# A change to a kernel

A Trainium2 kernel in raw Bass. Each change is traced through the code before it is run; then its result is given, and at the end why.

## The inputs

From the reference program:

~~~python
D_MODEL = 1024
BATCH = 1
SEQ = 2048
DEPTH = 1
DEC_BATCH = 1
DEC_SEQ = 32
PAST_LEN = 4096
CHUNK = 64
Q_BLOCK = 2 * CHUNK
HEAD_DIM = 64
D_R = D_MODEL // 2
D_F = D_MODEL - D_R
D_MIX = D_R + D_F
RWKV_HEADS = D_R // HEAD_DIM
FOX_HEADS = D_F // HEAD_DIM
DECAY_LORA = 64
A_LORA = 64
G_LORA = 128
RWKV_COLS = 3 * D_R + DECAY_LORA + A_LORA + G_LORA
FOX_COLS = 3 * D_F + FOX_HEADS + D_F
IN_COLS = RWKV_COLS + FOX_COLS
SHIFT = 2
N_EXPERTS = 32
N_GROUPS = 4
EXPERTS_PER_GROUP = N_EXPERTS // N_GROUPS
TOP_K = 2
D_EXPERT = D_MODEL // 2
MOE_BLOCK = 128
ALPHA = (2 * DEPTH) ** 0.25
BETA = (8 * DEPTH) ** -0.25
FORGET_BIAS = 3.0
LN_EPS = 1e-5
GN_EPS = 64e-5
QK_EPS = 1e-6
SCALE = HEAD_DIM ** -0.5
kernel_name = 'hybrid_rwkv7_fox_grouped_moe_stream_step'
~~~

The reference program's inputs, by name, type and shape:

~~~text
x_prompt: float32 [1, 2048, 1024]
x_sample: float32 [1, 32, 1024]
cache_fox_k: float32 [1, 1, 4096, 8, 64]
cache_fox_v: float32 [1, 1, 4096, 8, 64]
cache_fox_logf: float32 [1, 1, 4096, 8]
state_rwkv: float32 [1, 1, 8, 64, 64]
state_rwkv_shift: float32 [1, 1, 1, 1792]
w_in: float32 [1, 1024, 3848]
rwkv_mu: float32 [1, 1792]
rwkv_w0: float32 [1, 512]
rwkv_w2: float32 [1, 64, 512]
rwkv_a0: float32 [1, 512]
rwkv_a2: float32 [1, 64, 512]
rwkv_g2: float32 [1, 128, 512]
rwkv_k_k: float32 [1, 512]
rwkv_k_a: float32 [1, 512]
rwkv_r_k: float32 [1, 8, 64]
rwkv_lnx_w: float32 [1, 512]
rwkv_lnx_b: float32 [1, 512]
fox_b_f: float32 [1, 8]
fox_q_g: float32 [1, 64]
fox_k_g: float32 [1, 64]
w_out: float32 [1, 1024, 1024]
ln1_g: float32 [1, 1024]
ln1_b: float32 [1, 1024]
ln2_g: float32 [1, 1024]
ln2_b: float32 [1, 1024]
router_w: float32 [1024, 32]
router_b: float32 [32]
moe_w1: float32 [1, 32, 1024, 512]
moe_w3: float32 [1, 32, 1024, 512]
moe_w2: float32 [1, 32, 512, 1024]
~~~

## The kernel

This version passes the check below. Parts that the changes do not touch are left out, as marked.

~~~python
from contextlib import ExitStack
import concourse.bass as bass
from concourse import mybir
F32 = mybir.dt.float32
I32 = mybir.dt.int32
U32 = mybir.dt.uint32
ALU = mybir.AluOpType
ACT = mybir.ActivationFunctionType
AX_X = mybir.AxisListType.X
P = 128
D = 1024
KD = D // P
SEQ = 2048
NEW = 32
PAST = 4096
NT = SEQ // P
TILES = NT + 1
ROWS = TILES * P
HEADS = 8
# ... lines 20 to 37 left out
DECAY = 0.6065306597126334
FAR = -1e30
class Steps:
    def __init__(self, sem, names, ahead=1):
        self.sem, self.names, self.ahead, self.at = sem, names, ahead, 0
        assert len(set(names)) == len(names)
    def begin(self, eng):
        eng.nop().then_inc(self.sem, self.ahead * len(self.names))
    def done(self, name):
        assert self.names[self.at % len(self.names)] == name, (self.names[self.at % len(self.names)], name)
        self.at += 1
        return self.sem, 1
    def after(self, name, t):
        return self.sem, (t + self.ahead) * len(self.names) + self.names.index(name) + 1
def hold(eng, sem):
    eng.sem_inc(sem, 1)
# ... lines 54 to 64 stand in the diff
        keep[name] = ctx.enter_context(nc.sbuf_tensor(name, shape, dt))
        return keep[name]
    ready = ctx.enter_context(nc.semaphore("constants_ready"))
    keep["constants_ready"] = ready
    ident, ones, upto, before, after = (sb(n, [P, P]) for n in ("ident", "ones", "upto", "before", "after"))
    halves, causal = sb("halves", [P, P]), sb("causal", [P, P])
# ... lines 71 to 73 left out
    sb("logits", [P, TILES, EXPERTS])
# ... lines 75 to 95 left out
            def step(ins):
                n[0] += 1
                ins.then_inc(ready, 1)
                return n[0]
# ... lines 100 to 117 left out
def fox_projection(nc, io, keep):
    with ExitStack() as ctx:
        def sb(name, shape, dt=F32):
            return ctx.enter_context(nc.sbuf_tensor(name, shape, dt))
        def sem(name):
            return ctx.enter_context(nc.semaphore(name))
        psum = [ctx.enter_context(nc.psum_tensor(f"fp{b}", [P, 512], F32)) for b in range(8)]
# ... lines 125 to 131 stand in the diff
        carry = sb("f_carry", [P, HEADS])
        fb = sb("f_fb", [P, 4, HEADS])
        qk = sb("f_qk", [P, 2, DG])
        sq = sb("f_sq", [P, 2, DG])
        ss = sb("f_ss", [P, 3, 2 * HEADS])
# ... lines 137 to 140 left out
        lf = sb("f_lf", [P, 2, HEADS])
        negc = sb("f_negc", [P, HEADS])
        qT = sb("f_qT", [P, 2, DG])
        kT = sb("f_kT", [P, 2, DG])
        cT = sb("f_cT", [HEADS, 2, P])
        weights_loaded = sem("f_weights_loaded")
        x_loaded = [sem(f"f_x_loaded{s}") for s in (0, 1)]
# ... lines 148 to 164 stand in the diff
                sp.dma_start(qg[:, :], io["fox_q_g"].broadcast_to([P, DH])).then_inc(weights_loaded, 16)
# ... lines 166 to 172 stand in the diff
                sp.dma_start(v_out, vn[0:rows, slot, :]).then_inc(stored[slot], 16)
                sp.dma_start(io["og"][bass.ds(dst_row, P), :], og[:, slot, :]).then_inc(stored[slot], 16)
                for kind, src in (("qT", qT), ("kT", kT)):
                    sp.dma_start(io[kind][:, :, bass.ds(dst_row, P)].rearrange("a p t -> p a t"),
                                 src[:, slot, :].rearrange("p (a t) -> p a t", a=PAIRS)).then_inc(stored[slot], 16)
                sp.dma_start(io["cT"][:, bass.ds(dst_row, P)], cT[:, slot, :]).then_inc(stored[slot], 16)
            def stores_of(t, slot):
# ... lines 180 to 259 stand in the diff
                eng.activation(fb[:, 3, :], fb[:, 2, :], ACT.Ln, bias=1.0).then_inc(*act.done("l"))
                for n, (name, bank) in enumerate((("q", Q), ("k", K))):
# ... lines 262 to 277 stand in the diff
            eng.memset(carry[:, :], 0.0).then_inc(carry_zeroed, 1)
            eng.wait_ge(carry_zeroed, 1)
            eng.wait_ge(weights_loaded, 64)
            eng.tensor_scalar(qg[:, :], qg[:, :], SCALE, None, ALU.mult).then_inc(carry_zeroed, 1)
            eng.wait_ge(carry_zeroed, 2)
            def tile(t, slot, j):
# ... lines 284 to 314 left out
                for n, (name, out, g) in enumerate((("q", qn[:, :], qg), ("k", kn[:, slot, :], kg))):
                    heads = out.rearrange("p (h d) -> p h d", d=DH)
                    rs = ss[:, 2, n * HEADS:(n + 1) * HEADS].unsqueeze(2).broadcast_to([P, HEADS, DH])
                    eng.tensor_tensor(heads, qk[:, n, :].rearrange("p (h d) -> p h d", d=DH), rs, ALU.mult)\
                       .then_inc(*dve.done(f"{name}1"))
# ... lines 320 to 329 stand in the diff
            eng.wait_ge(*dve.after("carry", NT - 1))
# ... lines 331 to 334 left out
def rwkv(nc, io, keep):
    with ExitStack() as ctx:
        def sb(name, shape, dt=F32):
            return ctx.enter_context(nc.sbuf_tensor(name, shape, dt))
        def sem(name):
            return ctx.enter_context(nc.semaphore(name))
        bank = [ctx.enter_context(nc.psum_tensor(f"rp{b}", [P, 512], F32)) for b in range(8)]
# ... lines 342 to 344 left out
        mu = sb("r_mu", [P, RCH])
# ... lines 346 to 348 left out
        xT = sb("r_xT", [P, KD, P])
        pr = sb("r_pr", [P, RCH, P + 1])
        last = sb("r_last", [P, RCH])
        xs = sb("r_xs", [P, RCH, P])
# ... lines 353 to 356 left out
        ld, a, g, kk, sq, nrm, kf, beta = (quad("r_" + n) for n in ("ld", "a", "g", "kk", "sq", "nrm", "kf", "beta"))
        cum = sb("r_cum", [P, PAIRS, P + 1])
        e1 = sb("r_e1", [P, PAIRS, P + 1])
        e2, bt, kt, bv = (quad("r_" + n) for n in ("e2", "bt", "kt", "bv"))
# ... lines 361 to 366 left out
        X = sb("r_X", [P, 2, PAIRS, P])
# ... lines 368 to 381 left out
        weights_loaded = sem("r_weights_loaded")
        x_loaded = [sem(f"r_x_loaded{s}") for s in (0, 1)]
        out_stored = [sem(f"r_out_stored{s}") for s in (0, 1)]
        masks_ready = sem("r_masks_ready")
        pad_zeroed = sem("r_pad_zeroed")
# ... lines 387 to 392 stand in the diff
        uses = [("zw", 2, "act", "ld"), ("za", 3, "act", "a"), ("zg", 4, "act", "g"), ("ss", 5, "act", "nrm"),
                ("vT", 6, "act", "vT"), ("bs", 7, "dve", "bv"), ("bT", 6, "act", "bT"), ("kT", 7, "act", "kT"),
# ... lines 395 to 405 left out
        uses += [("rhs0", 2, "act", "rhs0"), ("rhs1", 3, "dve", "rhs1"), ("sa0", 4, "act", "sa0"),
                 ("sa1", 5, "dve", "sa1"), ("y0", 6, "act", "y0"), ("y1", 7, "act", "y1"), ("st", 2, "dve", "st1"),
                 ("mean", 3, "dve", "yc"), ("var", 4, "dve", "var")]
        pe = Steps(sem("r_pe_steps"), [u[0] for u in uses])
        act = Steps(sem("r_act_steps"), ["th", "sg", "ld", "a", "g", "nrm", "e1", "e2", "emid", "vT", "bT", "kT"]
# ... lines 411 to 423 stand in the diff
        def emptied(step, t):
            i = [u[0] for u in uses].index(step)
# ... lines 426 to 435 left out
        def over(ap, n=P):
            return ap.unsqueeze(2).broadcast_to([P, ap.shape[1], n])
        block = ctx.enter_context(nc.Block())
        @block.sync
        def _(sp):
# ... lines 441 to 457 left out
            with sp.Fori(0, NT // 2 - 1) as j:
                for slot in (0, 1):
                    t = 2 * j + slot
                    sp.wait_ge(*ppe.after("xT1", t))
                    sp.dma_start(x[:, slot, :], io["x_prompt"][0, bass.ds((t + 2) * P, P), :])\
                      .then_inc(x_loaded[slot], 16)
                    store(t, slot)
            sp.wait_ge(pad_zeroed, 1)
# ... lines 466 to 472 stand in the diff
                store(NT - 1, 1)
# ... lines 474 to 483 left out
            sp.wait_ge(shift_dma, 48)
# ... lines 485 to 487 left out
# ... lines 488 to 493 stand in the diff
                    s = 1 << level
                    if n:
                        eng.wait_ge(prepared, n)
# ... lines 497 to 506 left out
# ... lines 507 to 530 stand in the diff
            ppe.begin(eng)
            eng.wait_ge(keep["constants_ready"], keep["constants"])
            eng.wait_ge(weights_loaded, 16 * 12)
            eng.wait_ge(prepared, MASKS)
            ident = keep["ident"][:, :]
            def project_x(u, slot, turn):
                eng.wait_ge(x_loaded[slot], 16 * (turn + 1))
                for half in (0, 1):
                    eng.wait_ge(*pact.after("vl"[half], u - 1))
                    for k in range(4):
                        mm = eng.transpose(bank[half][:, k * P:(k + 1) * P], x[:, slot, half * 4 + k:D:KD], ident)
                    mm.then_inc(*ppe.done(f"xT{half}"))
            def project(u, name):
                n = "rkvl".index(name)
                eng.wait_ge(*pact.after(("xT1", "xT1", "r", "k")[n], u))
                b = four(bank[n % 2])
                for f in range(4 if n < 3 else 2):
                    c = (4 * n + f) * P
                    for k in range(KD):
                        mm = eng.matmul(b[:, f, :], w[:, k, c:c + P], xT[:, k, :], start=(k == 0), stop=(k == KD - 1))
                mm.then_inc(*ppe.done(name))
            def half_of(e):
                return slice(e * DH, (e + 1) * DH)
            def tile(t, slot, j, following=True):
                def start(step):
                    eng.wait_ge(*emptied(step, t))
# ... lines 557 to 563 stand in the diff
# ... lines 564 to 571 left out
                for p in range(PAIRS):
# ... lines 573 to 578 stand in the diff
                eng.matmul(b[:, :], keep["halves"][:, :], sq[:, :, :].rearrange("p a t -> p (a t)"), start=True, stop=True)\
                   .then_inc(*pe.done("ss"))
                if following:
# ... lines 582 to 706 left out
        def _(eng):
            act.begin(eng)
            pact.begin(eng)
            def project_x(u):
                for half in (0, 1):
                    eng.wait_ge(*ppe.after(f"xT{half}", u))
                    eng.copy(xT[:, half * 4:half * 4 + 4, :], four(bank[half])).then_inc(*pact.done(f"xT{half}"))
# ... lines 714 to 730 stand in the diff
                    for p in range(PAIRS):
                        ins = eng.activation(dst[:, p, :], four(bank_of({"ld": "zw", "a": "za"}[name]))[:, p, :],
                                             ACT.Sigmoid, bias=par[:, n, p:p + 1])
                    ins.then_inc(*act.done(name))
# ... lines 735 to 787 left out
        def _(eng):
# ... lines 789 to 795 left out
            eng.tensor_copy(mask2[:, 0, :], keep["before"][:, :])
            eng.tensor_copy(mask2[:, 1, :], keep["upto"][:, :])
# ... lines 798 to 804 left out
            def chained(*step_t):
                eng.wait_ge(*dve.after(*step_t))
            def tt(name, out_, a_, b_, op, t):
                eng.tensor_tensor(out_, a_, b_, op).then_inc(*dve.done(name))
# ... lines 809 to 830 stand in the diff
                chained("kkr", t)
                tt("sq", sq[:, :, :], kk[:, :, :], kk[:, :, :], ALU.mult, t)
# ... lines 833 to 836 left out
                for p in range(PAIRS):
                    ins = eng.tensor_tensor_scan(out=cum[:, p, 1:P + 1], data0=keep["ones"][:, :], data1=ld[:, p, :],
# ... lines 839 to 841 left out
                eng.tensor_scalar(cm[:, 0, :], cum[:, :, DH], DECAY, None, ALU.mult).then_inc(*dve.done("mid"))
                eng.tensor_scalar(cm[:, 1, :], cum[:, :, DH], -DECAY, None, ALU.mult).then_inc(*dve.done("nmid"))
                eng.wait_ge(*act.after("nrm", t))
                eng.tensor_scalar(nrm[:, :, :], nrm[:, :, :], 1e-12, None, ALU.max).then_inc(*dve.done("nmax"))
# ... lines 846 to 927 left out
                eng.scalar_tensor_tensor(out=y[:, :, :], in0=four(bank_of("mean")), scalar=-1.0 / DH, in1=y[:, :, :],
                                         op0=ALU.mult, op1=ALU.add).then_inc(*dve.done("yc"))
# ... lines 930 to 961 left out
def fox_prompt(nc, io, keep):
    with ExitStack() as ctx:
        def sb(name, shape, dt=F32):
            return ctx.enter_context(nc.sbuf_tensor(name, shape, dt))
        def sem(name):
            return ctx.enter_context(nc.semaphore(name))
        logits = ctx.enter_context(nc.psum_tensor("a_logits", [P, SEQ], F32))
# ... lines 969 to 973 left out
        pr = sb("a_p", [P, 2, SEQ])
        pT = sb("a_pT", [P, 2, SEQ])
        nmax = sb("a_nmax", [P, 2])
# ... lines 977 to 981 left out
# ... lines 982 to 1003 stand in the diff
                return (act if owner[t, c] else dve).after(f"T{t}_{c}", h)
            t, c = all_quads[n - 2]
            return (act if owner[t, c] else dve).after(f"T{t}_{c}", h - 1)
# ... lines 1007 to 1023 left out
        def _(eng):
            pe.begin(eng)
            eng.wait_ge(v_loaded, 16)
            eng.wait_ge(ones_set, 1)
# ... lines 1028 to 1041 stand in the diff
                    for c in range(quads[t]):
                        n = all_quads.index((t, c))
# ... lines 1044 to 1063 left out
        def empty_quad(eng, copy, t, c, h):
            n = min(4, t + 1 - 4 * c) * P
            eng.wait_ge(*pe.after(f"T{t}_{c}", h))
            eng.wait_ge(*(pe.after(f"o{t - 2}", h) if t > 1 else pe.after(f"o{NT - 2 + t}", h - 1)))
            return copy(pT[:, t % 2, 4 * c * P:4 * c * P + n], turned[all_quads.index((t, c)) % 2][:, 0:n])
        @block.scalar
        def _(eng):
# ... lines 1071 to 1088 stand in the diff
        @block.vector
        def _(eng):
            dve.begin(eng)
            def head(h, e, j):
                for t in range(NT + 1):
                    if t < NT:
                        n = (t + 1) * P
# ... lines 1096 to 1102 stand in the diff
                        for c in range(quads[u]):
                            if not owner[u, c]:
                                empty_quad(eng, eng.tensor_copy, u, c, h).then_inc(*dve.done(f"T{u}_{c}"))
                        eng.wait_ge(*act.after(f"exp{u}", h))
# ... lines 1107 to 1115 left out
def fox_sample(nc, io, keep):
    CT = PAST // P
# ... lines 1118 to 1120 left out
        def sb(name, shape, dt=F32):
            return ctx.enter_context(nc.sbuf_tensor(name, shape, dt))
        def sem(name):
            return ctx.enter_context(nc.semaphore(name))
        bank = [ctx.enter_context(nc.psum_tensor(f"sp{b}", [P, 512], F32)) for b in range(8)]
# ... lines 1126 to 1128 left out
        negc = sb("c_negc", [HEADS, NEW])
        lf = sb("c_lf", [P, CT, HEADS])
        suffix = sb("c_suffix", [HEADS, CT, P])
        totals = sb("c_totals", [HEADS, CT])
        cum = sb("c_cum", [HEADS, CT + 1])
# ... lines 1134 to 1136 left out
        kT = sb("c_kT", [P, 2, DG])
        v = sb("c_v", [P, CT + 1, DG])
        logit = sb("c_logit", [P, 2, KEYS])
        nmax = sb("c_nmax", [P, 2])
# ... lines 1141 to 1306 left out
            eng.tensor_tensor_scan(out=cum[:, 1:CT + 1], data0=keep["ones"][0:HEADS, 0:CT], data1=totals[:, :],
                                   initial=0.0, op0=ALU.mult, op1=ALU.add).then_inc(tails, 1)
# ... lines 1309 to 1335 left out
    for half in (0, 1):
        ins = eng.bn_stats(stats[:, half, :], z[:, half * 512:(half + 1) * 512])
# ... lines 1338 to 1353 left out
        def sb(name, shape, dt=F32):
            return ctx.enter_context(nc.sbuf_tensor(name, shape, dt))
        def sem(name):
            return ctx.enter_context(nc.semaphore(name))
# ... lines 1358 to 1373 left out
        weights_loaded = sem("m_weights_loaded")
# ... lines 1375 to 1377 left out
        held = sem("m_held")
# ... lines 1379 to 1513 left out
        def sb(name, shape, dt=F32):
            return ctx.enter_context(nc.sbuf_tensor(name, shape, dt))
        def sem(name):
            return ctx.enter_context(nc.semaphore(name))
        before = [ctx.enter_context(nc.psum_tensor(f"t_before{s}", [P, 512], F32)) for s in (0, 1)]
        total = [ctx.enter_context(nc.psum_tensor(f"t_total{s}", [P, 512], F32)) for s in (0, 1)]
        rb = sb("t_rb", [P, EXPERTS])
        score, sel, selm, gm, both, rank, base = (sb("t_" + n, [P, TILES, EXPERTS]) for n in (
            "score", "sel", "selm", "gm", "both", "rank", "base"))
# ... lines 1523 to 1561 left out
            def over(ap, rest):
                return ap.unsqueeze(2).broadcast_to([P, TILES, rest])
# ... lines 1564 to 1617 left out
        def sb(name, shape, dt=F32):
            return ctx.enter_context(nc.sbuf_tensor(name, shape, dt))
        def sem(name):
            return ctx.enter_context(nc.semaphore(name))
# ... lines 1622 to 1648 left out
            at(eng.tensor_tensor_scan(out=end[:, :], data0=keep["ones"][:, 0:EXPERTS], data1=nb[:, :], initial=0.0,
                                      op0=ALU.mult, op1=ALU.add))
# ... lines 1651 to 1681 left out
            at(eng.tensor_tensor_scan(out=bf[:, :], data0=keep["ones"][0:1, 0:BLOCKS], data1=fresh[:, :], initial=0.0,
                                      op0=ALU.mult, op1=ALU.add))
# ... lines 1684 to 1702 left out
        def sb(name, shape, dt=F32):
            return ctx.enter_context(nc.sbuf_tensor(name, shape, dt))
        def sem(name):
            return ctx.enter_context(nc.semaphore(name))
# ... lines 1707 to 1716 left out
        xT = sb("e_xT", [P, 2, KD, P])
# ... lines 1718 to 1724 left out
        x_loaded = [sem(f"e_x_loaded{s}") for s in (0, 1)]
        stored = [sem(f"e_stored{s}") for s in (0, 1)]
        held, sp_held = sem("e_pool_held"), sem("e_sp_held")
        xpe = Steps(sem("e_x_pe_steps"), ["xT0", "xT1"], ahead=2)
        xact = Steps(sem("e_x_act_steps"), ["xT0"])
# ... lines 1730 to 1777 left out
            def turn_x(b, s, j):
                eng.wait_ge(x_loaded[s], 16 * (j + 1))
                for half in (0, 1):
                    eng.wait_ge(*(xdve.after("xT1", b - 1) if half else xact.after("xT0", b - 1)))
                    for k in range(4):
                        mm = eng.transpose(XT[half][:, k * P:(k + 1) * P], x[:, s, 4 * half + k:D:KD], ident)
                    mm.then_inc(*xpe.done(f"xT{half}"))
# ... lines 1785 to 1819 left out
            def copy_x(b, s):
                eng.wait_ge(*xpe.after("xT0", b))
                eng.wait_ge(*pe.after("h3", b - 1))
                eng.copy(xT[:, s, 0:4, :], XT[0][:, :].rearrange("p (k t) -> p k t", k=4)).then_inc(*xact.done("xT0"))
# ... lines 1824 to 1846 left out
            def copy_x(b, s):
                eng.wait_ge(*xpe.after("xT1", b))
                eng.wait_ge(*pe.after("h3", b - 1))
                eng.tensor_copy(xT[:, s, 4:8, :], XT[1][:, :].rearrange("p (k t) -> p k t", k=4))\
                   .then_inc(*xdve.done("xT1"))
# ... lines 1852 to 1871 left out
        def sb(name, shape, dt=F32):
            return ctx.enter_context(nc.sbuf_tensor(name, shape, dt))
        def sem(name):
            return ctx.enter_context(nc.semaphore(name))
# ... lines 1876 to 1882 left out
        weights_loaded = sem("z_weights_loaded")
# ... lines 1884 to 1886 left out
        held, pool_held = sem("z_held"), sem("z_pool_held")
# ... lines 1888 to 1932 left out
            def tile(t, s, j):
                eng.wait_ge(*dve.after("eps", t))
                eng.activation(std[:, :], mv[:, 2:3], ACT.Sqrt).then_inc(*act.done("std"))
# ... lines 1936 to 1960 left out
        keep = constants(nc, ctx)
# ... lines 1962 to 1991 left out
    arrays, io = {}, {}
# ... lines 1993 to 1995 left out
        io[name] = nc.dram_tensor(f"in_{name}", a.shape, mybir.dt.from_np(a.dtype), kind="ExternalInput").ap()
    for name, shape, _ in _OUTS:
        io[name] = nc.dram_tensor(f"out_{name}", shape, F32, kind="ExternalOutput").ap()
    for name, shape, dt in _SCRATCH:
        io[name] = nc.dram_tensor(f"scratch_{name}", shape, dt, kind="Internal").ap()
# ... lines 2001 to 2003 left out
~~~

## The check

Each version is built for the chip and then run in the instruction-level simulator with its race detector on. The run must end, and the outputs must be finite and agree with the reference within bounds. A version can fail by a data race, a semaphore race, a deadlock, NaN or inf, wrong values, a read of memory that it has not written, or a refusal by the build. The simulator fills memory that was never written with NaN and refuses most reads of bytes that still belong to an earlier tile.

## Change 1, to the kernel above

~~~diff
--- before.py
+++ after.py
@@ -54,11 +54,11 @@
 def begin_stores(eng, stored, per_tile=16):
     for s in stored:
         eng.sem_inc(s, per_tile)
-def over_tiles(eng, tile):
+def over_tiles(eng, tile, **last):
     with eng.Fori(0, NT // 2) as j:
         for slot in (0, 1):
             tile(2 * j + slot, slot, j)
-    tile(NT, 0, NT // 2)
+    tile(NT, 0, NT // 2, **last)
 def constants(nc, ctx):
     keep = {}
     def sb(name, shape, dt=F32):
@@ -125,7 +125,7 @@
         X, Q, K, V, G, S, T = psum[0:2], psum[2], psum[3], psum[4], psum[5], psum[6], psum[7]
         w = sb("f_w", [P, KD, FCOLS])
         x = sb("f_x", [P, 2, D])
-        xT = sb("f_xT", [P, KD, P])
+        xT = sb("f_xT", [P, 2, KD, P])
         bf = sb("f_bf", [P, HEADS])
         qg = sb("f_qg", [P, DH])
         kg = sb("f_kg", [P, DH])
@@ -148,17 +148,21 @@
         stored = [sem(f"f_stored{s}") for s in (0, 1)]
         pool_ready = sem("f_pool_ready")
         carry_zeroed = sem("f_carry_zeroed")
-        pe = Steps(sem("f_pe_steps"), ["xT0", "xT1", "f", "q", "k", "v", "g", "cum", "qT", "kT", "cT"])
-        act = Steps(sem("f_act_steps"), ["xT0", "xT1", "e", "l", "q", "k", "v", "g", "rms", "qT"])
+        xpe = Steps(sem("f_x_pe_steps"), ["xT0", "xT1"])
+        xact = Steps(sem("f_x_act_steps"), ["xT0", "xT1"])
+        pe = Steps(sem("f_pe_steps"), ["f", "q", "k", "cum", "v", "g", "qT", "cT", "kT"])
+        act = Steps(sem("f_act_steps"), ["e", "l", "q", "k", "rms", "v", "g", "qT"])
         dve = Steps(sem("f_dve_steps"), [
             "fb", "negabs", "logf", "negc", "carry", "sq0", "ss0", "sq1", "ss1", "mean", "rs",
-            "q1", "q2", "k1", "k2", "kT", "cT"])
+            "q1", "q2", "k1", "k2", "cT", "kT"])
         STORES = 7
         block = ctx.enter_context(nc.Block())
         w_rows = io["w_in"][0].rearrange("(p k) n -> p k n", k=KD)
         @block.sync
         def _(sp):
             begin_stores(sp, stored, 16 * STORES)
+            for slot in (0, 1):
+                sp.dma_start(x[:, slot, :], io["x_prompt"][0, slot * P:(slot + 1) * P, :]).then_inc(x_loaded[slot], 16)
             sp.dma_start(w[:, :, :], w_rows[:, :, RCOLS:]).then_inc(weights_loaded, 16)
             with nc.allow_non_contiguous_dma(reason="small rows for all partitions"):
                 sp.dma_start(bf[:, :], io["fox_b_f"].broadcast_to([P, HEADS])).then_inc(weights_loaded, 16)
@@ -166,7 +170,7 @@
                 sp.dma_start(kg[:, :], io["fox_k_g"].broadcast_to([P, DH])).then_inc(weights_loaded, 16)
             def stores(t, slot, rows, dst_row, k_out, v_out, lf_out):
                 sp.wait_ge(*act.after("qT", t))
-                sp.wait_ge(*dve.after("cT", t))
+                sp.wait_ge(*dve.after("kT", t))
                 with nc.allow_non_contiguous_dma(reason="rows of 8 gates"):
                     sp.dma_start(lf_out, lf[0:rows, slot, :]).then_inc(stored[slot], 16)
                 sp.dma_start(k_out, kn[0:rows, slot, :]).then_inc(stored[slot], 16)
@@ -180,80 +184,85 @@
                 at = t * P
                 stores(t, slot, P, at, io["p_k"][bass.ds(at, P), :], io["p_v"][bass.ds(at, P), :],
                        io["p_lf"][bass.ds(at, P), :])
-            sp.dma_start(x[:, 0, :], io["x_prompt"][0, 0:P, :]).then_inc(x_loaded[0], 16)
             with sp.Fori(0, NT // 2 - 1) as j:
                 for slot in (0, 1):
                     t = 2 * j + slot
-                    sp.wait_ge(*pe.after("xT1", t - 1))
-                    sp.dma_start(x[:, 1 - slot, :], io["x_prompt"][0, bass.ds((t + 1) * P, P), :]).then_inc(
-                        x_loaded[1 - slot], 16)
+                    sp.wait_ge(*xpe.after("xT1", t))
+                    sp.dma_start(x[:, slot, :], io["x_prompt"][0, bass.ds((t + 2) * P, P), :]).then_inc(
+                        x_loaded[slot], 16)
                     stores_of(t, slot)
-            t = NT - 2
-            sp.wait_ge(*pe.after("xT1", t - 1))
-            sp.dma_start(x[:, 1, :], io["x_prompt"][0, (t + 1) * P:(t + 2) * P, :]).then_inc(x_loaded[1], 16)
-            stores_of(t, 0)
             sp.wait_ge(pool_ready, 1)
             sp.dma_start(x[0:NEW, 0, :], io["x_sample"][0]).then_inc(x_loaded[0], 16)
+            stores_of(NT - 2, 0)
             stores_of(NT - 1, 1)
             stores(NT, 0, NEW, NT * P, io["s_k"], io["s_v"], io["s_lf"])
             sp.wait_ge(stored[0], 16 * STORES * (NT // 2 + 2))
             sp.wait_ge(stored[1], 16 * STORES * (NT // 2 + 1))
         @block.gpsimd
         def _(pool):
-            pool.wait_ge(*pe.after("xT1", NT - 2))
+            pool.wait_ge(*xpe.after("xT1", NT - 2))
             pool.memset(x[:, 0, :], 0.0).then_inc(pool_ready, 1)
         @block.tensor
         def _(eng):
+            xpe.begin(eng)
             pe.begin(eng)
             eng.wait_ge(keep["constants_ready"], keep["constants"])
-            eng.wait_ge(weights_loaded, 64)
-            def tile(t, slot, j):
-                eng.wait_ge(x_loaded[slot], 16 * (j + 1))
+            def turn_x(u, slot, turn):
+                eng.wait_ge(x_loaded[slot], 16 * (turn + 1))
                 for half in (0, 1):
-                    eng.wait_ge(*act.after(f"xT{half}", t - 1))
+                    eng.wait_ge(*xact.after(f"xT{half}", u - 1))
                     for k in range(4):
                         c = half * 4 + k
                         mm = eng.transpose(X[half][:, k * P:(k + 1) * P], x[:, slot, c:D:KD], keep["ident"][:, :])
-                    mm.then_inc(*pe.done(f"xT{half}"))
-                eng.wait_ge(*act.after("xT1", t))
+                    mm.then_inc(*xpe.done(f"xT{half}"))
+            def tile(t, slot, j, following=True):
+                eng.wait_ge(*xact.after("xT1", t))
                 for name, a, n, out, owner in (("f", 3 * DG, HEADS, S[:, 0:HEADS], (dve, "fb")),
                                                ("q", 0, DG, Q[:, :], (act, "q")),
                                                ("k", DG, DG, K[:, :], (act, "k")),
                                                ("v", 2 * DG, DG, V[:, :], (act, "v")),
                                                ("g", 3 * DG + HEADS, DG, G[:, :], (act, "g"))):
+                    if name == "g" and following:
+                        turn_x(t + 1, 1 - slot, j + slot)
                     if name == "f":
                         eng.wait_ge(*dve.after("cT", t - 1))
                     else:
                         eng.wait_ge(*owner[0].after(owner[1], t - 1))
                     for k in range(KD):
-                        mm = eng.matmul(out, xT[:, k, :], w[:, k, a:a + n], start=(k == 0), stop=(k == KD - 1))
+                        mm = eng.matmul(out, xT[:, slot, k, :], w[:, k, a:a + n], start=(k == 0), stop=(k == KD - 1))
                     mm.then_inc(*pe.done(name))
-                eng.wait_ge(*dve.after("logf", t))
-                eng.matmul(S[:, 8:16], keep["upto"][:, :], lf[:, slot, :], start=True, stop=True)
-                eng.matmul(S[:, 16:24], keep["ones"][:, :], lf[:, slot, :], start=True, stop=True)\
-                   .then_inc(*pe.done("cum"))
+                    if name == "k":
+                        eng.wait_ge(*dve.after("logf", t))
+                        eng.matmul(S[:, 8:16], keep["upto"][:, :], lf[:, slot, :], start=True, stop=True)
+                        eng.matmul(S[:, 16:24], keep["ones"][:, :], lf[:, slot, :], start=True, stop=True)\
+                           .then_inc(*pe.done("cum"))
                 eng.wait_ge(*dve.after("q2", t))
                 eng.wait_ge(*dve.after("kT", t - 1))
                 for a in range(PAIRS):
                     mm = eng.transpose(T[:, a * P:(a + 1) * P], qn[:, a * P:(a + 1) * P], keep["ident"][:, :])
                 mm.then_inc(*pe.done("qT"))
+                eng.wait_ge(*dve.after("negc", t))
+                eng.transpose(S[0:HEADS, 128:128 + P], negc[:, :], keep["ident"][:, :]).then_inc(*pe.done("cT"))
                 eng.wait_ge(*dve.after("k2", t))
                 eng.wait_ge(*act.after("qT", t))
                 for a in range(PAIRS):
                     mm = eng.transpose(T[:, a * P:(a + 1) * P], kn[:, slot, a * P:(a + 1) * P], keep["ident"][:, :])
                 mm.then_inc(*pe.done("kT"))
-                eng.wait_ge(*dve.after("negc", t))
-                eng.transpose(S[0:HEADS, 128:128 + P], negc[:, :], keep["ident"][:, :]).then_inc(*pe.done("cT"))
-            over_tiles(eng, tile)
+            turn_x(0, 0, 0)
+            eng.wait_ge(weights_loaded, 64)
+            over_tiles(eng, tile, following=False)
         @block.scalar
         def _(eng):
+            xact.begin(eng)
             act.begin(eng)
-            def tile(t, slot, j):
+            def copy_x(u, slot):
                 for half in (0, 1):
-                    eng.wait_ge(*pe.after(f"xT{half}", t))
-                    eng.wait_ge(*pe.after("g", t - 1))
-                    eng.copy(xT[:, half * 4:half * 4 + 4, :], X[half][:, :].rearrange("p (k t) -> p k t", k=4))\
-                       .then_inc(*act.done(f"xT{half}"))
+                    eng.wait_ge(*xpe.after(f"xT{half}", u))
+                    if not (isinstance(u, int) and u == 0):
+                        eng.wait_ge(*pe.after("g", u - 2))
+                    eng.copy(xT[:, slot, half * 4:half * 4 + 4, :], X[half][:, :].rearrange("p (k t) -> p k t", k=4))\
+                       .then_inc(*xact.done(f"xT{half}"))
+            def tile(t, slot, j, following=True):
                 eng.wait_ge(*dve.after("negabs", t))
                 eng.activation(fb[:, 2, :], fb[:, 1, :], ACT.Exp).then_inc(*act.done("e"))
                 eng.wait_ge(*act.after("e", t))
@@ -262,16 +271,19 @@
                     eng.wait_ge(*pe.after(name, t))
                     eng.wait_ge(*dve.after(f"{name}1", t - 1))
                     eng.copy(qk[:, n, :], bank[:, :]).then_inc(*act.done(name))
+                eng.wait_ge(*dve.after("mean", t))
+                eng.activation(ss[:, 1, :], ss[:, 0, :], ACT.Sqrt).then_inc(*act.done("rms"))
                 eng.wait_ge(stored[slot], 16 * STORES * (j + 1))
                 eng.wait_ge(*pe.after("v", t))
                 eng.copy(vn[:, slot, :], V[:, :]).then_inc(*act.done("v"))
+                if following:
+                    copy_x(t + 1, 1 - slot)
                 eng.wait_ge(*pe.after("g", t))
                 eng.activation(og[:, slot, :], G[:, :], ACT.Sigmoid).then_inc(*act.done("g"))
-                eng.wait_ge(*dve.after("mean", t))
-                eng.activation(ss[:, 1, :], ss[:, 0, :], ACT.Sqrt).then_inc(*act.done("rms"))
                 eng.wait_ge(*pe.after("qT", t))
                 eng.copy(qT[:, slot, :], T[:, :]).then_inc(*act.done("qT"))
-            over_tiles(eng, tile)
+            copy_x(0, 0)
+            over_tiles(eng, tile, following=False)
         @block.vector
         def _(eng):
             dve.begin(eng)
@@ -320,10 +332,10 @@
                     eng.wait_ge(*dve.after(f"{name}1", t))
                     eng.tensor_tensor(heads, heads, g[:, :].unsqueeze(1).broadcast_to([P, HEADS, DH]), ALU.mult)\
                        .then_inc(*dve.done(f"{name}2"))
+                eng.wait_ge(*pe.after("cT", t))
+                eng.tensor_copy(cT[:, slot, :], S[0:HEADS, 128:128 + P]).then_inc(*dve.done("cT"))
                 eng.wait_ge(*pe.after("kT", t))
                 eng.tensor_copy(kT[:, slot, :], T[:, :]).then_inc(*dve.done("kT"))
-                eng.wait_ge(*pe.after("cT", t))
-                eng.tensor_copy(cT[:, slot, :], S[0:HEADS, 128:128 + P]).then_inc(*dve.done("cT"))
             with eng.Fori(0, NT // 2) as j:
                 for slot in (0, 1):
                     tile(2 * j + slot, slot, j)
@@ -387,6 +399,7 @@
         prepared = sem("r_prepared")
         MASKS = 2 * LEVELS + 2
         cleared = sem("r_cleared")
+        pool_held = sem("r_pool_held")
         held = sem("r_held")
         state_pe, state_dve, state_dma = sem("r_state_pe"), sem("r_state_dve"), sem("r_state_dma")
         shift_dma = sem("r_shift_dma")
@@ -411,13 +424,14 @@
                     + [f"t{e}_{n}" for n in range(2, LEVELS + 1) for e in (0, 1)]
                     + ["rhs0", "sa0", "y0", "y1", "std"])
         dve = Steps(sem("r_dve_steps"), [
-            "head", "last", "diff", "mix", "xs", "kkr", "sq", "scan", "mid", "nmid", "nmax", "rn", "kk", "beta",
+            "kkr", "sq", "scan", "mid", "nmid", "nmax", "rn", "kk", "beta",
             "ka1", "ka2", "kf", "A", "R", "B", "K", "rk1", "rk2", "sbar", "bv"]
             + ["mab0", "x0_1", "mab1", "x1_1", "mrb0", "mrb1", "mk00", "mk01", "xT0_1", "xT1_1", "mk10", "mk11"]
             + [f"{k}{e}_{n}" for n in range(2, LEVELS + 1) for e in (0, 1) for k in ("xT", "x")
                if not (k == "x" and n == LEVELS)]
             + ["rhs1", "sa1", "st1", "st2", "yc", "ysq", "var", "rstd", "y1", "y2", "y3", "y4", "out"])
         pool = Steps(sem("r_pool_steps"), ["X", "XT"])
+        mix = Steps(sem("r_mix_steps"), ["head", "last", "diff", "mix", "xs"])
         ppe = Steps(sem("r_proj_pe_steps"), ["xT0", "xT1", "r", "k", "v", "l"])
         pact = Steps(sem("r_proj_act_steps"), ["xT0", "xT1", "r", "k", "v", "l"])
         engines = {"act": act, "dve": dve}
@@ -466,7 +480,7 @@
             sp.dma_start(x[0:NEW, 0, :], io["x_sample"][0]).then_inc(x_loaded[0], 16)
             store(NT - 2, 0)
             with nc.allow_non_contiguous_dma(reason="one frame, channels in rows"):
-                sp.wait_ge(*dve.after("last", NT - 1))
+                sp.wait_ge(*mix.after("last", NT - 1))
                 sp.dma_start(by_channel(io["p_shift"]), last[:, :]).then_inc(shift_dma, 16)
                 sp.wait_ge(shift_dma, 16)
                 sp.dma_start(last[:, :], by_channel(io["state_rwkv_shift"][0, 0])).then_inc(shift_dma, 16)
@@ -488,6 +502,7 @@
         @block.gpsimd
         def _(eng):
             pool.begin(eng)
+            mix.begin(eng)
             n = 0
             for turned in (0, 1):
                 for level in range(LEVELS):
@@ -507,24 +522,47 @@
                     eng.affine_select(out=cols, in_=cols, compare_op=ALU.is_ge, fill=0.0, base=low + s - 1,
                                       pattern=[[2 * s, nb], [0, s]], channel_multiplier=-1).then_inc(masks_ready, 2)
                     n += 1
+            def shift(u):
+                def step(name, ins):
+                    ins.then_inc(*mix.done(name))
+                    eng.wait_ge(*mix.after(name, u))
+                eng.wait_ge(*pact.after("l", u))
+                eng.wait_ge(*mix.after("xs", u - 1))
+                hold(eng, pool_held)
+                step("head", eng.tensor_copy(pr[:, :, 0:1], last[:, :].unsqueeze(2)))
+                hold(eng, pool_held)
+                step("last", eng.tensor_copy(last[:, :].unsqueeze(2), pr[:, :, P:P + 1]))
+                if not (isinstance(u, int) and u == 0):
+                    eng.wait_ge(*pe.after("vT", u - 1))
+                    eng.wait_ge(*dve.after("bv", u - 1))
+                step("diff", eng.tensor_tensor(xs[:, :, :], pr[:, :, 0:P], pr[:, :, 1:P + 1], ALU.subtract))
+                step("mix", eng.tensor_tensor(xs[:, :, :], xs[:, :, :], over(mu[:, :]), ALU.mult))
+                step("xs", eng.tensor_tensor(xs[:, :, :], xs[:, :, :], pr[:, :, 1:P + 1], ALU.add))
             def tile(t, slot, j):
                 eng.wait_ge(*pe.after(f"ut1_{LEVELS}", t - 1))
-                hold(eng, held)
+                hold(eng, pool_held)
                 eng.tensor_copy(X[:, :, :, :].rearrange("p e a t -> p (e a) t"),
                                 keep["ident"][:, :].unsqueeze(1).broadcast_to([P, HEADS, P]))\
                    .then_inc(*pool.done("X"))
                 eng.wait_ge(*pe.after("sa1", t - 1))
-                hold(eng, held)
+                hold(eng, pool_held)
                 eng.tensor_copy(XT[:, :, :, :].rearrange("p e a t -> p (e a) t"),
                                 keep["ident"][:, :].unsqueeze(1).broadcast_to([P, HEADS, P]))\
                    .then_inc(*pool.done("XT"))
+            eng.wait_ge(prepared, MASKS)
+            shift(0)
             with eng.Fori(0, NT // 2 - 1) as j:
                 for slot in (0, 1):
                     tile(2 * j + slot, slot, j)
+                    shift(2 * j + slot + 1)
+            tile(NT - 2, 0, NT // 2 - 1)
             eng.wait_ge(*ppe.after("xT1", NT - 2))
             eng.memset(x[:, 0, :], 0.0).then_inc(pad_zeroed, 1)
-            for t in (NT - 2, NT - 1, NT):
-                tile(t, t % 2, t // 2)
+            shift(NT - 1)
+            tile(NT - 1, 1, NT // 2 - 1)
+            eng.wait_ge(shift_dma, 32)
+            shift(NT)
+            tile(NT, 0, NT // 2)
         @block.tensor
         def _(eng):
             pe.begin(eng)
@@ -557,7 +595,6 @@
                     return bank_of(step)
                 if following:
                     project_x(t + 1, 1 - slot, j + slot)
-                    project(t + 1, "r")
                 b = four(start("zw"))
                 eng.wait_ge(*act.after("th", t))
                 for p in range(PAIRS):
@@ -573,6 +610,7 @@
                     mm = eng.matmul(b[:, p, :], g2[:, p * P:(p + 1) * P], sg[:, :], start=True, stop=True)
                 mm.then_inc(*pe.done("zg"))
                 if following:
+                    project(t + 1, "r")
                     project(t + 1, "k")
                 b = start("ss")
                 eng.wait_ge(*dve.after("sq", t))
@@ -714,17 +752,17 @@
             def project(u, name):
                 n = "rkvl".index(name)
                 eng.wait_ge(*ppe.after(name, u))
-                eng.wait_ge(*dve.after("xs", u - 1))
+                eng.wait_ge(*mix.after("xs", u - 1))
                 m = 4 if n < 3 else 2
                 eng.copy(pr[:, 4 * n:4 * n + m, 1:P + 1], four(bank[n % 2])[:, 0:m, :]).then_inc(*pact.done(name))
             def tile(t, slot, j, following=True):
-                if following:
-                    project_x(t + 1)
-                eng.wait_ge(*dve.after("xs", t))
+                eng.wait_ge(*mix.after("xs", t))
                 eng.wait_ge(*pe.after("zw", t - 1))
                 eng.activation(th[:, :], xs[0:LORA, 12, :], ACT.Tanh).then_inc(*act.done("th"))
                 eng.wait_ge(*pe.after("zg", t - 1))
                 eng.activation(sg[:, :], xs[:, 13, :], ACT.Sigmoid).then_inc(*act.done("sg"))
+                if following:
+                    project_x(t + 1)
                 for name, dst, n, readers in (("ld", ld, 0, "scan"), ("a", a, 1, "ka1")):
                     eng.wait_ge(*pe.after({"ld": "zw", "a": "za"}[name], t))
                     eng.wait_ge(*dve.after(readers, t - 1))
@@ -809,22 +847,7 @@
             def heads4(ap):
                 return ap.unsqueeze(1).broadcast_to([P, PAIRS, P])
             def tile(t, slot, j, final=False):
-                chained("last", t - 1)
-                chained("xs", t - 1)
-                if final:
-                    eng.wait_ge(shift_dma, 32)
-                eng.tensor_copy(pr[:, :, 0:1], last[:, :].unsqueeze(2)).then_inc(*dve.done("head"))
-                chained("head", t)
-                eng.wait_ge(*pact.after("l", t))
-                eng.tensor_copy(last[:, :].unsqueeze(2), pr[:, :, P:P + 1]).then_inc(*dve.done("last"))
-                eng.wait_ge(*pe.after("vT", t - 1))
-                chained("bv", t - 1)
-                tt("diff", xs[:, :, :], pr[:, :, 0:P], pr[:, :, 1:P + 1], ALU.subtract, t)
-                chained("diff", t)
-                tt("mix", xs[:, :, :], xs[:, :, :], over(mu[:, :]), ALU.mult, t)
-                chained("mix", t)
-                tt("xs", xs[:, :, :], xs[:, :, :], pr[:, :, 1:P + 1], ALU.add, t)
-                chained("xs", t)
+                eng.wait_ge(*mix.after("xs", t))
                 xr, xk, xv = xs[:, 0:4, :], xs[:, 4:8, :], xs[:, 8:12, :]
                 eng.wait_ge(*pe.after("bs", t - 1))
                 tt("kkr", kk[:, :, :], xk, over(par[:, 2, :]), ALU.mult, t)
@@ -982,22 +1005,29 @@
         ones_set = sem("a_ones_set")
         quads = [-(-(t + 1) // 4) for t in range(NT)]
         all_quads = [(t, c) for t in range(NT) for c in range(quads[t])]
-        owner = {tc: n % 2 for n, tc in enumerate(all_quads)}
+        owner = {(t, c): 2 * c < quads[t] for t, c in all_quads}
         pe_names, dve_names, act_names = [], [], []
         for t in range(NT + 1):
             if t < NT:
                 pe_names.append(f"s{t}")
                 dve_names.append(f"max{t}")
-                act_names.append(f"exp{t}")
             if t > 0:
                 for c in range(quads[t - 1]):
                     pe_names.append(f"T{t - 1}_{c}")
                     (act_names if owner[t - 1, c] else dve_names).append(f"T{t - 1}_{c}")
                 pe_names.append(f"o{t - 1}")
                 dve_names += [f"inv{t - 1}", f"o{t - 1}"]
+            if t < NT:
+                act_names.append(f"exp{t}")
         pe = Steps(sem("a_pe_steps"), pe_names)
         act = Steps(sem("a_act_steps"), act_names)
         dve = Steps(sem("a_dve_steps"), dve_names)
+        half = SEQ // 2
+        first_col = [half * (t % 2) if (t + 1) * P <= half else 0 for t in range(NT)]
+        def logits_read(t, h):
+            if t == 0:
+                return act.after(f"exp{NT - 1}", h - 1)
+            return act.after(f"exp{t - 2 if (t + 1) * P <= half else t - 1}", h)
         def emptied(n, h):
             if n >= 2:
                 t, c = all_quads[n - 2]
@@ -1028,14 +1058,15 @@
             def head(h, e, j):
                 eng.wait_ge(qk_loaded[e], 48 * (j + 1))
                 def scores(t):
-                    eng.wait_ge(*(act.after(f"exp{t - 1}", h) if t else act.after(f"exp{NT - 1}", h - 1)))
-                    n = (t + 1) * P
+                    if t != 1:
+                        eng.wait_ge(*logits_read(t, h))
+                    n, at = (t + 1) * P, first_col[t]
                     for a in range(0, n, 512):
                         m = min(512, n - a)
                         last = a + m == n
-                        mm = eng.matmul(logits[:, a:a + m], q[:, e, t * P:(t + 1) * P], k[:, e, a:a + m],
+                        mm = eng.matmul(logits[:, at + a:at + a + m], q[:, e, t * P:(t + 1) * P], k[:, e, a:a + m],
                                         start=True, stop=not last)
-                    eng.matmul(logits[:, n - P:n], keep["ident"][:, :], keep["causal"][:, :], start=False, stop=True)\
+                    eng.matmul(logits[:, at + n - P:at + n], keep["ident"][:, :], keep["causal"][:, :], start=False, stop=True)\
                        .then_inc(*pe.done(f"s{t}"))
                 def attend(t):
                     eng.wait_ge(*act.after(f"exp{t}", h))
@@ -1071,18 +1102,18 @@
             act.begin(eng)
             def head(h, e, j):
                 for t in range(NT + 1):
+                    if t > 0:
+                        for c in range(quads[t - 1]):
+                            if owner[t - 1, c]:
+                                empty_quad(eng, eng.copy, t - 1, c, h).then_inc(*act.done(f"T{t - 1}_{c}"))
                     if t < NT:
                         n = (t + 1) * P
                         eng.wait_ge(*dve.after(f"max{t}", h))
                         prev = (t - 2, h) if t > 1 else (NT - 2 + t, h - 1)
                         eng.wait_ge(*pe.after(f"o{prev[0]}", prev[1]))
                         eng.wait_ge(*dve.after(f"inv{prev[0]}", prev[1]))
-                        eng.activation(pr[:, t % 2, 0:n], logits[:, 0:n], ACT.Exp, bias=nmax[:, t % 2:t % 2 + 1],
+                        eng.activation(pr[:, t % 2, 0:n], logits[:, first_col[t]:first_col[t] + n], ACT.Exp, bias=nmax[:, t % 2:t % 2 + 1],
                                        accum_out=total[:, t % 2:t % 2 + 1]).then_inc(*act.done(f"exp{t}"))
-                    if t > 0:
-                        for c in range(quads[t - 1]):
-                            if owner[t - 1, c]:
-                                empty_quad(eng, eng.copy, t - 1, c, h).then_inc(*act.done(f"T{t - 1}_{c}"))
             with eng.Fori(0, PAIRS) as j:
                 for e in (0, 1):
                     head(2 * j + e, e, j)
@@ -1096,7 +1127,7 @@
                         eng.wait_ge(*pe.after(f"s{t}", h))
                         prev = (t - 2, h) if t > 1 else (NT - 2 + t, h - 1)
                         eng.wait_ge(*act.after(f"exp{prev[0]}", prev[1]))
-                        eng.tensor_reduce(nmax[:, t % 2:t % 2 + 1], logits[:, 0:n], AX_X, ALU.max, negate=True)\
+                        eng.tensor_reduce(nmax[:, t % 2:t % 2 + 1], logits[:, first_col[t]:first_col[t] + n], AX_X, ALU.max, negate=True)\
                            .then_inc(*dve.done(f"max{t}"))
                     if t > 0:
                         u = t - 1
~~~

### Trace

1. The diff, in order.
 - `over_tiles` passes keywords to the last tile.
 - `xT` gains a slot dimension.
 - New `xpe`/`xact` take xT0 and xT1; the fox step lists are reordered.
 - SP loads x two tiles ahead, and stores wait on `kT`.
 - Pool waits on `xpe`.
 - PE gains `turn_x`, an earlier `cum`, and `cT` before `kT`.
 - ACT gains `copy_x` and an earlier `rms`.
 - DVE swaps `cT` and `kT`.
 - In rwkv, head/last/diff/mix/xs move from DVE to Pool under `mix`, with `pool_held`; PE's "r" moves after zg and ACT's `project_x` after sg.
 - In fox_prompt, `owner`, the act order, `first_col` and `logits_read` change.

2. Do the `x_loaded` counts match? `turn_x(t + 1, 1 - slot, j + slot)`:
 - t=0 asks slot 1 for 16, t=1 asks slot 0 for 32, t=14 asks slot 1 for 128, t=15 asks slot 0 for 144.
 - Slot 0 receives 1 initial load, 7 loop loads and the sample, 9*16=144. Slot 1 receives 1+7 loads, 128.
 - Each reload follows `xpe.after("xT1", t)`, so the slot has been read and two loads never overlap on one semaphore.
 - The sample follows `pool_ready`, and that memset follows xT1 of tile 14. The counts agree.

3. Can SP stall the fox pipeline? The sample load precedes `stores_of(14)` and follows stores of 13. PE reaches xT1 of 14 inside tile 13. Tile 13's ACT needs `stored[1]` from tile 11 only, already queued. Tile 16 needs stores of 14, queued after the sample load, which tile 15 consumes. No cycle. Final waits: slot 0 has 1+8+1=10 groups, as `NT // 2 + 2` asks.

4. Two-slot xT. `copy_x(u)` writes slot u%2 after `pe.after("g", u - 2)`; that "g" was the slot's last reader. At t=0, u=1: (-1+1)*9+5+1=6, met by the begin of 9. For u=0 the wait is skipped and nothing has been read. X banks: `turn_x` waits on `xact` of u-1, and u=0 needs 1 or 2 of the 2 begun. PE's tile waits `xact.after("xT1", t)` before reading. Growth is 4 KiB beside a 65,792-byte `w`.

5. Fox order against names. PE runs f,q,k,cum,v,g,qT,cT,kT; ACT runs e,l,q,k,rms,v,g,qT; DVE ends cT,kT. All match their lists. Is there a cycle? PE's cum waits for logf, which needs f and ACT's e and l. ACT's rms needs mean, which needs q, k and the cum-dependent steps, all before v on PE. `copy_x` needs `turn_x`, issued before g. None closes a loop.

6. Bank S now receives cT earlier. Could DVE's carry, the step after negc, still be using S when PE writes cT? The wait on negc alone leaves carry open. But PE has already passed `dve.after("q2", t)` for qT, and q2's count lies beyond carry's. Next f waits for DVE cT. Bank T: kT waits for act qT, and next qT waits for dve kT. That collision closes on q2, not on negc.

7. rwkv shift on Pool. Operands pr, xs, last, mu are SBUF, partition for partition, so GpSimd may handle them. Each step waits for its own `mix` count: head of u=0 waits for 6, from 5 begun plus 1. pr arrives through `pact.after("l", u)`; ACT overwrites pr only after `mix.after("xs", u - 1)`. mu comes transitively: PE waited for the weights before the projection whose copy Pool awaits. The initial value of `last` is set in lines left out; Pool waits `prepared, MASKS`, and PE waited for the same.

8. xs overwritten while tile u-1 runs on. `diff` waits for `pe vT u-1` and `dve bv u-1`, the old pair. ACT's th and sg are behind vT, because PE waited for them. Does DVE after bv read xs? The old code needed only `chained("bv", t - 1)`; the later DVE lines are partly left out, and printed yc does not read xs. ACT, SP and DVE waits that are printed now name `mix`; hidden ones cannot be judged.

9. Removed DVE waits. `chained("xs", t)` formerly implied all of tile t-1 on DVE was complete. Now only kkr can start without that; it writes kk after `pe bs t-1` and, through mix, dve bv t-1. The following `chained("kkr", t)` restores the count for everything behind it. Printed lines show no later-than-bv use of kk.

10. rwkv liveness.
 - Pool order is shift(t), tile(t), shift(t+1). tile(t) needs PE steps of t-1; shift(t+1) needs l of t+1, made during tile t, plus vT and bv of t.
 - ACT waits mix xs t, then th and sg, then copies x. PE issues project_x(t+1) before zw and r after zg; zw and zg need th and sg, already ahead in ACT's stream. The ACT "r" copy is in hidden lines, but a place after the x copies and before the vT copy is served.
 - At the end, Pool tile(14) needs sa1 of 13, then memset frees the sample load, then shift(15). SP waits mix last 15, moves `last` out and in, and Pool waits 32 before shift(16). store(14) ahead of it does not depend on shift(16). This ends.

11. fox_prompt halves. For t≤7 odd tiles use columns 1024 up (banks 2-3), even tiles banks 0-1; t=7 ends at 2048.
 - Scores t=2..7 wait for exp t-2, same half, and exp follows that half's max.
 - t=1 has no wait. Could exp15 of the previous head still read banks 2-3? PE passed that wait for s0.
 - t=8 spans banks 0-2 and waits for exp7, behind exp6 on ACT.
 - The causal matmul with `start=False` lands in its chunk's bank, freshly started there.
 - Reads by max and exp use the same `first_col`. Two engines on opposite halves are in different banks, which the Trainium skill's PSUM page allows.

12. New owners and ACT order. c=0 goes to ACT; with four quads c=0,1 go to ACT and 2,3 to DVE. The total is 40 quads, even, so `n % 2` parity holds over heads; n=0,1 look back to (15,2),(15,3), DVE's, covered at first by begin. Names now put T{t-1} before exp t, as the code does. ACT's T{t-1} needs PE's attend(t-1), which needs exp{t-1}, earlier on ACT; nothing there needs exp t. DVE's max t needs s t, which for t≥8 needs exp t-1. No loop.

13. Weighing. The riskiest new access is Pool's write of xs under a still-running tile, closed by the vT and bv waits as far as printed. Next is cT into S, closed by q2. What remains is stale `dve` names in hidden lines, which nothing printed shows. The forecast is a pass.

Verdict before the run: it passes the check (chance of passing: 83 in 100).

### Result

The version passed the check.

## Why change 1 passed

A near version failed with a data race:

~~~text
PsumBankConflict: PSUM bank conflict (core 0): PE WRITE(a_logits) and the earlier Activation READ(a_logits) both use PSUM bank 2, partitions 0-31, and nothing orders them: the earlier instruction is Activation instruction #984 and engine PE is only synchronized with Activation instructions through #983.
Prior Instruction I-6238 : ACT Activation wait:S[a_dve_steps]>=R[Activation_tmp_6235] out=[dt.float32@a_p_set+2048:[[4096, 128], [1, 1024]], dt.float32@a_total_set+1:[[2, 128], [1, 1]]] in=[dt.float32@a_logits_set+1024:[[2048, 128], [1, 1024]], dt.float32@a_nmax_set+1:[[2, 128], [1, 1]], 1, 0] func=ActivationFunctionType.Exp  update:S[a_act_steps]++1
[cut]
~~~

From that version to this one (the hunks that bear on the fault; 10 others are left out):

~~~diff
--- before.py
+++ after.py
@@ -1017,5 +1028,5 @@
             if t == 0:
                 return act.after(f"exp{NT - 1}", h - 1)
-            return act.after(f"exp{max(0, t - 2) if first_col[t] != first_col[t - 1] else t - 1}", h)
+            return act.after(f"exp{t - 2 if (t + 1) * P <= half else t - 1}", h)
         def emptied(n, h):
             if n >= 2:
~~~

The place where the change could most easily break is tile 8 of `fox_prompt`, where the half-and-half layout of `logits` ends. `first_col` puts tile 7 at columns 1024 to 2047, banks 2 and 3. Tile 8 has 1152 columns from column 0, so its last chunk, columns 1024 to 1151, lies in bank 2, which `exp7` still reads. `logits_read` ends in `t - 2 if (t + 1) * P <= half else t - 1`; for t = 8 the test is 1152 <= 1024, false, so PE waits for `exp7`.

The near version tested `first_col[t] != first_col[t - 1]`. At t = 8 that compares 0 with 1024, so PE waited only for `exp6`. Its message fits: ACT #984 is an Exp that reads `a_logits_set+1024`, 1024 elements, and writes `a_p_set+2048`, slot 1. That is `exp7`. PE was synchronized only through #983, and the bank is 2. The PE write is not named by step; likely the third chunk of `s8`.

The rule is in the message, and the Trainium skill's PSUM page states it for the chip: two engines on one bank and quadrant at once collide. For t = 2 to 7 neighbours use different banks, so `exp{t-2}` suffices there.

The trace in hindsight. The forecast was right. Step 11 decided it: "t=8 spans banks 0-2 and waits for exp7" is exactly the wait that the near version lacked. Two statements are wrong or incomplete, though neither changes the outcome. Step 8 says that the old code needed only `chained("bv", t - 1)`, but the old `chained("head", t)`, which also stood before "diff", already waited for every DVE step of tile t-1; so the old code shows nothing about DVE reads of `xs` after "bv". Step 12 leaves out the tiles with three quads: `2 * c < quads[t]` gives c=0 and c=1 to ACT there too. The counts recompute: 144 and 128 for `x_loaded`, 6 against a begin of 9 for "g", 6 for the first "head", 40 quads.

Steps 5, 6, 7, 8, 9 and 10 rest partly on left-out lines: DVE's reads of bank S, the first value of `last`, PE's waits before zg, later uses of `xs` and `kk`, and the place of ACT's "r" copy. The pass settles these doubts for the simulator only.

To carry over. When a buffer is split into halves for some tiles and used whole by later ones, check the first tile that spans both halves: its wait must cover the last reader of every bank it writes, not just of the bank where it starts.
